# A change to a kernel

A Trainium2 kernel in Tile. Each change is traced through the code before it is run; then its result is given, and at the end why.

## The inputs

From the reference program:

~~~python
D_MODEL = 1024
BATCH = 1
SEQ = 256
DEPTH = 1
DEC_BATCH = 1
DEC_SEQ = 2048
PAST_LEN = 512
GRID_W = 64
MIX_W = D_MODEL
GROUP_W = MIX_W // 4
N_IN_BLOCKS = 10
D_FF = 4 * D_MODEL
EPS = 1e-6
F_MIN = 1e-30
ADA_CHUNKS = 6
CONV_K = 31
CONV_PAD = CONV_K // 2
GM_CHUNK = 128
GM_HEADS = 4
GM_HD = GROUP_W // GM_HEADS
HG_HEADS = 4
HG_DK = GROUP_W // HG_HEADS
HG_CHUNK = 64
S5_IN = 16
S5_GROUPS = GROUP_W // S5_IN
S5_P = 64
POS_BASE = 10000.0
kernel_name = 'hybrid_diffusion_ctx_prefix_step'
_first_inputs = setup_inputs
_narrow_inputs = setup_inputs
~~~

The reference program's inputs, by name, type and shape:

~~~text
x_prompt: float32 [1, 256, 1024]
x_sample: float32 [1, 2048, 1024]
state_hgrn: float32 [1, 1, 2, 4, 64, 64]
state_s5_re: float32 [1, 1, 2, 16, 64]
state_s5_im: float32 [1, 1, 2, 16, 64]
c: float32 [1, 1024]
c_ctx: float32 [1024]
norm1_g: float32 [1, 1024]
norm2_g: float32 [1, 1024]
ada_w: float32 [1, 1024, 6144]
ada_b: float32 [1, 6144]
w_in: float32 [1, 1024, 2560]
conv_w: float32 [1, 31, 256]
conv_b: float32 [1, 256]
conv_ln_g: float32 [1, 256]
conv_ln_b: float32 [1, 256]
gmlp_norm_g: float32 [1, 256]
gmlp_ws: float32 [1, 4, 128, 128]
gmlp_bs: float32 [1, 4, 128]
hgrn_lb_logits: float32 [2, 1, 256]
hgrn_norm_g: float32 [1, 256]
s5_a_re: float32 [1, 2, 16, 64]
s5_a_im: float32 [1, 2, 16, 64]
s5_log_dt: float32 [1, 2, 16]
s5_b_re: float32 [1, 2, 16, 64, 16]
s5_b_im: float32 [1, 2, 16, 64, 16]
s5_c_re: float32 [1, 2, 16, 16, 64]
s5_c_im: float32 [1, 2, 16, 16, 64]
s5_d: float32 [1, 256]
s5_glu_w: float32 [1, 256, 256]
s5_glu_b: float32 [1, 256]
w_out: float32 [1, 1024, 1024]
mlp_w1: float32 [1, 1024, 4096]
mlp_w2: float32 [1, 4096, 1024]
final_norm_g: float32 [1024]
~~~

## The kernel

This version passes the check below. Parts that the changes do not touch are left out, as marked.

~~~python
import math
from contextlib import ExitStack
import numpy as np
import concourse.bass as bass
import concourse.tile as tile
from concourse import mybir
from concourse._compat import with_exitstack
F32 = mybir.dt.float32
F32R = mybir.dt.float32r
I32 = mybir.dt.int32
AF = mybir.ActivationFunctionType
ALU = mybir.AluOpType
AX = mybir.AxisListType
PSUM = bass.MemoryType.PSUM
DRAM = bass.MemoryType.DRAM
D_MODEL = 1024
GW = 256
GRID_W = 64
EPS = 1e-6
F_MIN = 1e-30
CONV_K = 31
PAD = 15
HEADS = 4
DK = 64
S5G = 16
S5L = 8
CTX = 256
LAT = 2048
TOK = CTX + LAT
JC = CTX // S5L
JL = LAT // S5L
J = JC + JL
CH = 128
NCH = TOK // CH
TWO_PI = 2.0 * math.pi
BLOCKS = [(0, 256, 0)] + [(256 + 512 * i, 512, 1) for i in range(4)]
DEFER = (1, 3)
AHEAD = 2
X0 = 3132
ROT = ((0, 1, 2, 3), (0, 1))
P1_ORDER = [1, 2, 3, 4, 0]
class Carve:
    def __init__(self, tile_):
        self.t, self.end, self.tags, self.n = tile_, 0, {}, {}
    def tile(self, shape, dt, tag, name, bufs=1):
        size = int(np.prod(shape[1:]))
        if tag not in self.tags:
            self.tags[tag] = (self.end, size)
            self.end += size * bufs
        at, most = self.tags[tag]
        i = self.n[tag] = (self.n.get(tag, -1) + 1) % bufs
        assert size <= most and self.end <= self.t.shape[1]
        v = self.t[:, at + i * most:at + i * most + size]
        if len(shape) > 2:
            v = v.rearrange("p (a b) -> p a b", a=shape[1])
        return v
@with_exitstack
def trunk_kernel(ctx, tc, I, O):
    nc = tc.nc
    V, A, G, PE, SP = nc.vector, nc.scalar, nc.gpsimd, nc.tensor, nc.sync
    dram = ctx.enter_context(tc.tile_pool(name="dram", bufs=1, space=DRAM))
    cst = ctx.enter_context(tc.tile_pool(name="cst", bufs=1))
    wts = ctx.enter_context(tc.tile_pool(name="wts", bufs=1))
    act = ctx.enter_context(tc.tile_pool(name="act", bufs=1))
    psums = {}
    uid = [0]
    def nm(s):
        uid[0] += 1
        return f"{s}_{uid[0]}"
    def pg():
        return psums["g"].tile([128, 512], F32, tag="pg", name=nm("pg"))
    def pa():
        return psums["a"].tile([128, 512], F32, tag="pa", name=nm("pa"))
    def pb():
        return psums["b"].tile([128, 512], F32, tag="pb", name=nm("pb"))
    def pdd():
        return psums["d"].tile([128, 512], F32, tag="pd", name=nm("pd"))
    def psc():
        return psums["s"].tile([128, 1024], F32, tag="ps", name=nm("psc"))
    def f32(ap):
        return ap.bitcast(F32)
    def const(name, shape, src, dt=F32, pool=None, q=None):
        t = (pool or cst).tile(shape, dt, tag=name, name=name)
        (q or SP).dma_start(t, src)
        return t
    s5p = cst.tile([128, 3, 16], F32, tag="s5p", name="s5p")
    A.dma_start(s5p, I["s5_par"])
    cond = const("cond", [128, 8, 2], I["cond"], q=A)
    adab = const("adab", [128, 48], I["ada_b"], q=A)
    n1g = const("n1g", [128, 8], I["norm1_g"], q=A)
    sel = const("sel", [128, 2], I["sel"], q=A)
    lbl = const("lbl", [128, 4], I["hgrn_lb_logits"], q=A)
    ident = const("ident", [128, 128], I["ident"], q=A)
    ones = cst.tile([128, 128], F32, tag="ones", name="ones")
    V.memset(ones, 1.0)
    hones = cst.tile([128, 128], F32, tag="hones", name="hones")
    G.memset(hones, 0.0)
    G.memset(hones[0:64, 0:64], 1.0)
    G.memset(hones[64:128, 64:128], 1.0)
    hind = cst.tile([128, 2], F32, tag="hind", name="hind")
    V.tensor_copy(hind, hones[:, 0:128:64])
    epsb = cst.tile([128, 1], F32, tag="epsb", name="epsb")
    V.memset(epsb, EPS)
    lb = cst.tile([128, 4], F32, tag="lb", name="lb")
    omlb = cst.tile([128, 4], F32, tag="omlb", name="omlb")
    lbt = cst.tile([128, 4], F32, tag="lbt", name="lbt")
    def lower_bounds():
        V.tensor_tensor(lb, lbl, lbl, ALU.subtract)
        A.activation(lb, lb, AF.Exp)
        V.reciprocal(lbt, lb)
        V.tensor_tensor(lb, lb, lbt, ALU.mult)
        V.tensor_tensor(lb, lb, lb, ALU.subtract)
        V.tensor_scalar(omlb, lb, -1.0, 1.0, ALU.mult, ALU.add)
    nlo = [0]
    def wtile():
        return wts.tile([128, 2, 1024], F32R, tag="whl", name=nm("whl"), bufs=4)
    def split_unit(raw, pool_only, w=1024, every=3, t=None):
        t = t or wtile()
        hi, lo = t[:, 0, :], t[:, 1, :]
        A.activation(hi[:, :w], raw[:, :w], AF.Copy)
        nlo[0] += 1
        if pool_only or nlo[0] % every == 0:
            for h_ in (slice(0, 512), slice(512, w)):
                G.tensor_tensor(lo[:, h_], raw[:, h_], f32(hi[:, h_]), ALU.subtract)
        else:
            V.tensor_tensor(lo[:, :w], raw[:, :w], f32(hi[:, :w]), ALU.subtract)
        return hi, lo
    def load_unit(src, pool_only=True, every=3):
        raw = wts.tile([128, 1024], F32, tag="wraw", name=nm("wraw"), bufs=3)
        SP.dma_start(raw, src)
        return split_unit(raw, pool_only, every=every)
    kept = {}
    def kept_unit(name, i, pool_only=True, every=3, keep=True):
        t = wtile()
        if (name, i) in kept:
            SP.dma_start(f32(t), f32(kept[name, i]))
            return t[:, 0, :], t[:, 1, :]
        raw = wts.tile([128, 1024], F32, tag="wraw", name=nm("wraw"), bufs=3)
        SP.dma_start(raw, I[name][i])
        split_unit(raw, pool_only, every=every, t=t)
        kept[name, i] = dt_(f"{name}_hl{i}", [128, 2, 1024], F32R)
        SP.dma_start(f32(kept[name, i]), f32(t))
        return t[:, 0, :], t[:, 1, :]
    def gemm_cm(ps, n, unit, hs, ts=None):
        ts = ts or slice(0, n)
        hi, lo = unit
        for k in range(8):
            wh, wl = hi[:, k * 128:(k + 1) * 128], lo[:, k * 128:(k + 1) * 128]
            xh, xl = hs[k]
            PE.matmul(ps[:, :n], wh, xh[:, ts], start=k == 0, stop=False)
            PE.matmul(ps[:, :n], wh, xl[:, ts], start=False, stop=False)
            PE.matmul(ps[:, :n], wl, xh[:, ts], start=False, stop=k == 7)
    csil = cst.tile([128, 8, 2], F32, tag="csil", name="csil")
    A.activation(csil, cond, AF.Sigmoid)
    V.tensor_tensor(csil, csil, cond, ALU.mult)
    adaT = cst.tile([128, 48, 2], F32, tag="adaT", name="adaT")
    gs1 = cst.tile([128, 2, 8], F32, tag="gs1", name="gs1")
    gs2 = cst.tile([128, 2, 8], F32, tag="gs2", name="gs2")
    def dt_(name, shape, dt=F32):
        return dram.tile(shape, dt, tag=name, name=name)
    NB = len(BLOCKS)
    hD = [dt_(f"hD{b}", [2, 128, 8, BLOCKS[b][1]], F32R) for b in range(NB)]
    mixD = [dt_(f"mixD{b}", [128, 8, BLOCKS[b][1]]) for b in range(NB)]
    qD = [dt_(f"qD{b}", [128, 4, BLOCKS[b][1]]) for b in range(NB)]
    oD = [dt_(f"oD{b}", [128, 2, BLOCKS[b][1]]) for b in range(NB)]
    uD = [dt_(f"uD{b}", [128, 2, BLOCKS[b][1]]) for b in range(NB)]
    s5uD = [dt_("s5uDc", [CTX, GW]), dt_("s5uDl", [LAT, GW])]
    s5yD = [dt_("s5yDc", [CTX, GW]), dt_("s5yDl", [LAT, GW])]
    phcD = dt_("phcD", [128, 1024])
    smD = dt_("smD", [128, 72 * 16])
    kdD = dt_("kdD", [16, S5G, 15, 16])
    tabD = dt_("tabD", [S5G, 128, 640])
    def xblock(pool, b, bufs=1, w=None, halves=1, engs=None, pos=False):
        t0, n, _ = BLOCKS[b]
        x8 = pool.tile([128, 8, w or n], F32, tag="x8", name=nm("x8"), bufs=bufs)
        for h_ in range(halves):
            ks = slice(h_ * 8 // halves, (h_ + 1) * 8 // halves)
            SP.dma_start(x8[:, ks, :n], I["xT"][:, t0:t0 + n].rearrange("(k p) t -> p k t", p=128)[:, ks])
            if pos and h_ == 0:
                SP.dma_start(posr, I["pos_r"])
                SP.dma_start(posc, I["pos_c"])
        if b > 0:
            r0 = (t0 - CTX) // GRID_W
            nr = n // GRID_W
            for k in range(8):
                v = x8[:, k, :n].rearrange("p (r c) -> p r c", c=GRID_W)
                if k < 4:
                    p_ = posr[:, k, r0:r0 + nr].unsqueeze(2).to_broadcast([128, nr, GRID_W])
                else:
                    p_ = posc[:, k - 4, :].unsqueeze(1).to_broadcast([128, nr, GRID_W])
                (engs or (G, V))[k % len(engs or (G, V))].tensor_tensor(v, v, p_, ALU.add)
        return x8
    def rms_rstd(pool, x8, n, eng=None, ps=None, cols=False):
        acc = None
        for k in range(8):
            sq = pool.tile([128, x8.shape[2]], F32, tag="sq", name=nm("sq"), bufs=2)
            A.activation(sq[:, :n], x8[:, k, :n], AF.Square)
            if acc is None:
                acc = sq
            else:
                (eng or G).tensor_tensor(acc[:, :n], acc[:, :n], sq[:, :n], ALU.add)
        ps = ps or pa()
        if cols:
            return rstd_cols(acc, n, 1.0 / D_MODEL, ps)
        PE.matmul(ps[:, :n], ones, acc[:, :n], start=True, stop=True)
        return rstd_of(ps, n, 1.0 / D_MODEL)
    def rstd_sums(sq, n, ps, heads=1):
        ind = hind if heads > 1 else ones[:, 0:1]
        for i in range(n // 128):
            PE.matmul(ps[:, i * heads:(i + 1) * heads], sq[:, i * 128:(i + 1) * 128], ind, start=True, stop=True)
    def rstd_rows(n, scale, ps, heads=1, in_place=False, sums=None):
        m = n // 128
        r = act.tile([128, 8], F32, tag="rcol", name=nm("rcol"), bufs=2)[:, :m * heads]
        A.activation(r, ps[:, :m * heads] if sums is None else sums, AF.Sqrt, bias=epsb, scale=scale)
        V.reciprocal(r, r)
        for i in range(m):
            for h in range(heads):
                w = 128 // heads
                PE.matmul(ps[h * w:(h + 1) * w, i * 128:(i + 1) * 128],
                          r[:, i * heads + h:i * heads + h + 1].to_broadcast([128, w]), ident, start=True, stop=True)
        if in_place:
            return ps
        rstd = act.tile([128, 512], F32, tag="rstd", name=nm("rstd"), bufs=2)
        A.activation(rstd[:, :n], ps[:, :n], AF.Copy)
        return rstd
    def rstd_cols(sq, n, scale, ps, heads=1, in_place=False):
        rstd_sums(sq, n, ps, heads=heads)
        return rstd_rows(n, scale, ps, heads, in_place)
    def rstd_of(ps, n, scale, in_place=False):
        A.activation(ps[:, :n], ps[:, :n], AF.Sqrt, bias=epsb, scale=scale)
        rstd = ps if in_place else act.tile([128, 512], F32, tag="rstd", name=nm("rstd"), bufs=2)
        V.reciprocal(rstd[:, :n], ps[:, :n])
        return rstd
    def hl(pool, w=512):
        hi = pool.tile([128, w], F32R, tag="hi", name=nm("hi"))
        lo = pool.tile([128, w], F32R, tag="lo", name=nm("lo"))
        return hi, lo
    def modulate1(pool, hpool, x8, n, rstd, gain, shift, k, w=512, t=None):
        if t is None:
            t = pool.tile([128, w], F32, tag="hm", name=nm("hm"), bufs=2)
        V.scalar_tensor_tensor(t[:, :n], x8[:, k, :n], gain[:, k:k + 1], rstd[:, :n], ALU.mult, ALU.mult)
        hi, lo = hl(hpool, w)
        A.activation(hi[:, :n], t[:, :n], AF.Identity, bias=shift[:, k:k + 1])
        V.scalar_tensor_tensor(lo[:, :n], t[:, :n], shift[:, k:k + 1], f32(hi[:, :n]), ALU.add, ALU.subtract)
        return hi, lo
    def modulate(pool, hpool, x8, n, rstd, gain, shift, w=512, hms=None):
        return [modulate1(pool, hpool, x8, n, rstd, gain, shift, k, w, hms and hms[k % 2]) for k in range(8)]
    rt8 = cst.tile([128, 16], F32, tag="rt8", name="rt8")
    def s5_pack(pk):
        cut = lambda o, k: pk[:, 16 * o:16 * o + 16 * k]
        pw = {q: (cut(2 + i, 1), cut(3 + i, 1)) for i, q in ((0, 1), (2, 2), (4, 4))}
        pb = [cut(8 + 16 * i, 16).rearrange("p (g n) -> p g n", g=16) for i in range(2)]
        pc = [cut(40 + 16 * i, 16).rearrange("p (g n) -> p g n", g=16) for i in range(2)]
        return cut(0, 1), cut(1, 1), pw, pb, pc
    def cmul(eng, o, a, b, tmp):
        eng.tensor_tensor(o[0], a[0], b[0], ALU.mult)
        eng.tensor_tensor(tmp, a[1], b[1], ALU.mult)
        eng.tensor_tensor(o[0], o[0], tmp, ALU.subtract)
        eng.tensor_tensor(o[1], a[0], b[1], ALU.mult)
        eng.tensor_tensor(tmp, a[1], b[0], ALU.mult)
        eng.tensor_tensor(o[1], o[1], tmp, ALU.add)
    def s5_small(sp):
        def sm(tag, shape=(128, 16)):
            return sp.tile(list(shape), F32, tag=tag, name=nm(tag))
        are, aim, ldt = (s5p[:, i, :] for i in range(3))
        pk = sm("pk", (128, 72 * 16))
        cfr, cfi, pw, pb, pc = s5_pack(pk)
        def tt(o, a, b, op):
            V.tensor_tensor(o, a, b, op)
# ... lines 270 to 288 left out
        MAGIC = 12582912.0
# ... lines 290 to 292 left out
        def reduce_angle(r, th, kk):
            V.tensor_scalar(kk, th, 1.0 / TWO_PI, MAGIC, ALU.mult, ALU.add)
            V.tensor_scalar(kk, kk, MAGIC, None, ALU.subtract)
            V.scalar_tensor_tensor(r, kk, -C1, th, ALU.mult, ALU.add)
            V.scalar_tensor_tensor(r, kk, -C2, r, ALU.mult, ALU.add)
            V.scalar_tensor_tensor(r, kk, -C3, r, ALU.mult, ALU.add)
            V.tensor_scalar(r, r, 3.1415925, -3.1415925, ALU.min, ALU.max)
        def sincos(si, co, cm1, r):
            A.activation(si, r, AF.Sin)
            A.activation(cm1, r, AF.Sin, scale=0.5)
            V.scalar_tensor_tensor(cm1, cm1, -2.0, cm1, ALU.mult, ALU.mult)
            V.tensor_scalar(co, cm1, 1.0, None, ALU.add)
# ... lines 305 to 330 left out
        def csq(o, a):
            tt(o[0], a[0], a[0], ALU.mult)
            tt(t1, a[1], a[1], ALU.mult)
            tt(o[0], o[0], t1, ALU.subtract)
            V.scalar_tensor_tensor(o[1], a[0], 2.0, a[1], ALU.mult, ALU.mult)
# ... lines 336 to 355 left out
    def s5_tables(sp, scr, small):
        def sm(tag, shape=(128, 16)):
            return sp.tile(list(shape), F32, tag=tag, name=nm(tag))
# ... lines 359 to 383 left out
        def cm(o, a, br, bi, g_, n):
            t = [sm(x, (128, 512))[:, :2 * g_ * n].rearrange("p (r g n) -> p r g n", r=2, n=n) for x in ("tA", "tB")]
            for t_, b_ in zip(t, (br, bi)):
                V.tensor_tensor(t_, a, b_.unsqueeze(1).unsqueeze(3).to_broadcast([128, 2, g_, n]), ALU.mult)
            V.tensor_tensor(o[:, 0], t[0][:, 0], t[1][:, 1], ALU.subtract)
            V.tensor_tensor(o[:, 1], t[0][:, 1], t[1][:, 0], ALU.add)
        for q in range(4):
# ... lines 391 to 403 left out
            for ri in range(2):
# ... lines 405 to 407 left out
                ps = psums["t" if q < 2 else "u"].tile([128, 512], F32, tag="pt", name=nm("pt"))
# ... lines 409 to 422 left out
                for ri in range(2):
                    V.tensor_scalar(bz[lo_:hi_, ri, :, o_:o_ + 16], t[lo_:hi_, ri, 0:4, 0:16],
                                    -1.0 if ri else 1.0, None, ALU.mult)
            ks = sm("ks", (64, 4, 8, 16))
            ps = psums["t" if q < 2 else "u"].tile([128, 512], F32, tag="pt", name=nm("pt"))
            for j in range(4):
                for ri in range(2):
                    PE.matmul(ps[0:96, j * 128:(j + 1) * 128], bz[:, ri, j, :], t[:, ri, 4 + j, 0:128],
                              start=ri == 0, stop=ri == 1)
            pv = ps.rearrange("p (g d c) -> p g d c", g=4, d=8)
            A.activation(ks[0:16], pv[0:16], AF.Copy)
            A.activation(ks[32:48], pv[32:48, :, ::-1, :], AF.Copy)
            V.tensor_tensor(k0[:, gs, :], k0[:, gs, :], pv[64:80, :, 0, :], ALU.add)
            SP.dma_start(kdD[:, gs, 8:15, :], ks[0:16, :, 1:8, :])
            SP.dma_start(kdD[:, gs, 0:7, :], ks[32:48, :, 0:7, :])
            SP.dma_start(kdD[:, gs, 7, :], k0[:, gs, :])
    def s5_kernels():
        for s in range(8):
            SP.dma_start(tabD[:, 16 * s:16 * s + 16, 0:128].rearrange("g c f -> c g f"),
                         kdD[:, :, 7 - s:15 - s, :].rearrange("c g d o -> c g (d o)"))
    def ada_late(ap_):
        c32 = cond32(ap_)
        for q in range(16):
            aws = []
            for r in range(2):
                aw = ap_.tile([128, 4, 256], F32, tag="awt", name=nm("awt"), bufs=2)
                SP.dma_start(aw, I["ada_w1"][q, :, 4 * r:4 * r + 4, :])
                aws.append(aw)
            ada_unit(pb(), aws, c32, ap_, slice(16 + 2 * q, 18 + 2 * q), A)
            if q == 11:
                for c in range(2):
                    V.scalar_tensor_tensor(gs2[:, c, :], adaT[:, 32:40, c], 1.0, n2g, ALU.add, ALU.mult)
            yield
    tot = cst.tile([128, 4, NCH], F32, tag="tot", name="tot")
    def pass1_save(b, hs):
        n = BLOCKS[b][1]
        if b != P1_ORDER[-1]:
            for k in range(8):
                SP.dma_start(f32(hD[b][0, :, k, :]), f32(hs[k][0][:, :n]))
                SP.dma_start(f32(hD[b][1, :, k, :]), f32(hs[k][1][:, :n]))
    def pass1_h(b, xp, hp, pre):
        t0, n, c = BLOCKS[b]
        x8, rstd = pre
        hs = modulate(xp, hp, x8, n, rstd, gs1[:, c, :], adaT[:, 0:8, c])
        pass1_save(b, hs)
        return hs
    def pass1_x(b, xp):
        x8 = xblock(xp, b, w=512, halves=4)
        return x8, rms_rstd(xp, x8, BLOCKS[b][1], V)
    def gemm_tm(ps, w, xs, wh, wl, first, last):
        xh, xl = xs
        PE.matmul(ps[:, :w], xh, wh, start=first, stop=False)
        PE.matmul(ps[:, :w], xl, wh, start=False, stop=False)
        PE.matmul(ps[:, :w], xh, wl, start=False, stop=last)
    def t_out(b, i, ps, vt, p1):
        A.activation(vt[:, i, :], ps[:, 0:256], AF.Copy)
        st = p1.tile([128, 256], F32, tag="st", name=nm("st"), bufs=2)
        A.activation(st, ps[:, 256:512], AF.Copy)
        r0 = BLOCKS[b][0] + i * 128
        dst = s5uD[0][r0:r0 + 128, :] if b == 0 else s5uD[1][r0 - CTX:r0 - CTX + 128, :]
        SP.dma_start(dst, st)
    def vt_tile(p1):
        return p1.tile([128, 4, 256], F32, tag="vt", name=nm("vt"), bufs=2)
    def q_out(b, ps, p1):
        n = BLOCKS[b][1]
        qn = p1.tile([128, 512], F32, tag="qn", name=nm("qn"))
        A.activation(qn[:, :n], ps[:, :n], AF.Sigmoid)
        V.tensor_tensor(qn[:, :n], ps[:, :n], qn[:, :n], ALU.mult)
        return qn
    def f_tile(p1):
        return p1.tile([128, 1024], F32, tag="f", name=nm("f"), bufs=2)
    def f_out(b, h, ps, f):
        n = BLOCKS[b][1]
        v = f[:, (h % 2) * n:(h % 2 + 1) * n]
        A.activation(v, ps[:, :n], AF.Sigmoid)
        A.activation(v, v, AF.Identity, bias=lb[:, h:h + 1], scale=omlb[:, h:h + 1])
    def pass1_t(b, hs, p1):
        us = [kept_unit("w_p1t", i) for i in range(4)]
        vt = vt_tile(p1)
        for i in range(BLOCKS[b][1] // CH):
            ps = pg()
            for k in range(8):
                wh, wl = (x[:, (k % 2) * 512:(k % 2) * 512 + 512] for x in us[k // 2])
                gemm_tm(ps, 512, [x[:, i * 128:(i + 1) * 128] for x in hs[k]], wh, wl, k == 0, k == 7)
            t_out(b, i, ps, vt, p1)
        return vt
    def pass1_g(b, pair, hs, p1):
        n = BLOCKS[b][1]
        ps = pg()
        gemm_cm(ps, n, kept_unit("w_p1c", 3 * pair), hs)
        qn = q_out(b, ps, p1)
        f = f_tile(p1)
        for hh in range(2):
            ps = pg()
            gemm_cm(ps, n, kept_unit("w_p1c", 3 * pair + 1 + hh), hs)
            f_out(b, 2 * pair + hh, ps, f)
        return qn, f
    def cond32(rpool):
        c32 = rpool.tile([128, 8, 32], F32, tag="c32", name=nm("c32"))
        G.memset(c32, 0.0)
        G.tensor_copy(c32[:, :, 0:2], csil)
        return c32
    def ada_unit(pt, aws, c32, rpool, blocks, eng=None):
        for r in range(2):
            for j in range(4):
                PE.matmul(pt[32 * j:32 * j + 32, 0:256], c32[:, 4 * r + j, :], aws[r][:, j, :],
                          start=r == 0, stop=r == 1)
        row = rpool.tile([128, 256], F32, tag="row", name=nm("row"))
        A.activation(row, pt[:, 0:256], AF.Copy)
        for j in range(2):
            PE.matmul(pt[:, 256 + 2 * j:258 + 2 * j], row[:, j * 128:(j + 1) * 128], sel, start=True, stop=True)
        if eng is A:
            for j, o in enumerate(range(blocks.start, blocks.stop)):
                A.activation(adaT[:, o, :], pt[:, 256 + 2 * j:258 + 2 * j], AF.Identity, bias=adab[:, o:o + 1])
            return
        V.tensor_tensor(adaT[:, blocks, :], pt[:, 256:260].rearrange("p (j c) -> p j c", j=2),
                        adab[:, blocks].unsqueeze(2).to_broadcast([128, 2, 2]), ALU.add)
    def first_block(b, adap, xp, hp, p1):
        t0, n, c = BLOCKS[b]
        m = n // CH
        w = 512 + 2 * 128
        def load(k):
            aw = adap.tile([128, 8, 256], F32, tag="aw", name=nm("aw"), bufs=2)
            SP.dma_start(aw, I["ada_w0"][k])
            raw = wts.tile([128, 1024], F32, tag="wraw", name=nm("wraw"), bufs=3)
            SP.dma_start(raw[:, 0:512], I["w_p1t"][k // 2][:, (k % 2) * 512:(k % 2) * 512 + 512])
            SP.dma_start(raw[:, 512:w].rearrange("p (u f) -> p u f", u=2),
                         I["w_p1c"][0:2, :, k * 128:(k + 1) * 128].rearrange("u p f -> p u f"))
            return aw, raw
        c32 = cond32(adap)
        x8 = xblock(xp, b, w=512, halves=4, engs=(V, G, V), pos=True)
        loads = [load(k) for k in range(4)]
        yield
        ps = pg()
        for k in range(0, 8, 2):
            sq = [xp.tile([128, 512], F32, tag=tag, name=nm("sq"), bufs=2) for tag in ("sq", "hm")]
            for i in range(2):
                A.activation(sq[i][:, :n], x8[:, k + i, :n], AF.Square)
            V.tensor_tensor(sq[0][:, :n], sq[0][:, :n], sq[1][:, :n], ALU.add)
            PE.matmul(ps[:, :n], ones, sq[0][:, :n], start=k == 0, stop=k == 6)
        rstd = rstd_of(ps, n, 1.0 / D_MODEL)
        yield
        pts, pcs = None, None
        hs, ws_ = [], []
        def ready(k):
            aw, raw = loads[k]
            ada_unit(pa(), (aw[:, 0:4], aw[:, 4:8]), c32, adap, slice(k, k + 9, 8))
            V.scalar_tensor_tensor(gs1[:, :, k], adaT[:, 8 + k, :], 1.0, n1g[:, k:k + 1].to_broadcast([128, 2]),
                                   ALU.add, ALU.mult)
            hs.append(modulate1(xp, hp, x8, n, rstd, gs1[:, c, :], adaT[:, 0:8, c], k))
            ws_.append(split_unit(raw, True, w))
        ready(0)
        for k in range(8):
            if k < 7:
                ready(k + 1)
            hi, lo = ws_[k]
            if k == 0:
                pts = [psums["w"].tile([128, 512], F32, tag="pw", name=nm("pw")) for _ in range(m - 1)] + [pg()]
                pcs = [pg(), pg()]
            for i in range(m):
                gemm_tm(pts[i], 512, [x[:, i * 128:(i + 1) * 128] for x in hs[k]], hi[:, 0:512], lo[:, 0:512],
                        k == 0, k == 7)
            for i in range(2):
                ws = slice(512 + 128 * i, 640 + 128 * i)
                PE.matmul(pcs[i][:, :n], hi[:, ws], hs[k][0][:, :n], start=k == 0, stop=False)
                PE.matmul(pcs[i][:, :n], hi[:, ws], hs[k][1][:, :n], start=False, stop=False)
                PE.matmul(pcs[i][:, :n], lo[:, ws], hs[k][0][:, :n], start=False, stop=k == 7)
            if k + 4 < 8:
                loads.append(load(k + 4))
        state0.append((b, pts, pcs, hs, p1))
    state0 = []
    def first_out():
        b, pts, pcs, hs, p1 = state0[0]
        m, n = len(pts), BLOCKS[b][1]
        pass1_save(b, hs)
        vt = vt_tile(p1)
        qn = q_out(b, pcs[0], p1)
        f = f_tile(p1)
        f_out(b, 0, pcs[1], f)
        for i in (m - 1,) + tuple(range(m - 1)):
            t_out(b, i, pts[i], vt, p1)
        ps = pg()
        gemm_cm(ps, n, kept_unit("w_p1c", 2), hs)
        f_out(b, 1, ps, f)
        first.extend((hs, vt, (qn, f)))
    first = []
    def hgrn_local(b, pair, qn, f, vt, p1, qz, Sx, masks_):
        t0, n, c = BLOCKS[b]
        n2 = 2 * n
        m = n // CH
        m2 = 2 * m
        c0 = t0 // CH
        def w(tag):
            return p1.tile([128, 1024], F32, tag=tag, name=nm(tag), bufs=2)
        kt, q, at = w("kt"), w("q"), w("at")
        f = f[:, :n2]
        for hh in range(2):
# ... lines 620 to 623 left out
        al = p1.tile([128, 256], F32, tag="al", name=nm("al"), bufs=2)
        def score(sc, i, z, c, x):
            for j in range(128 // c):
                s_, t_ = (slice(i * 128 + c * r, i * 128 + c * r + c) for r in (j, j ^ x))
                PE.matmul(sc[c * j:c * j + c, c * i:c * i + c], kt[:, s_], z[:, t_], start=True, stop=True)
        def blocks(sc, c):
            return sc[:, :c * m2].rearrange("p (m t) -> p m t", t=c)
# ... lines 631 to 637 left out
        tnx = p1.tile([128, 768], F32, tag="tnx", name=nm("tnx"), bufs=2)
        a3 = at[:, :n2].rearrange("p (m t) -> p m t", t=128)
        for lv in range(7):
            cs = 1 << lv
            mm = n2 // (2 * cs)
            def v4(t, lo_, hi_, half):
                return t[lo_:hi_, :n2].rearrange("p (m two c) -> p m two c", two=2, c=cs)[:, :, half, :]
            tv = tcur.rearrange("p (m two) -> p m two", two=2)
            def tb(lo_, hi_, half):
                return tv[lo_:hi_, :, half:half + 1].to_broadcast([64, mm, cs])
            if lv < len(qz):
                z = qz[lv]
            else:
                z = p1.tile([128, 1024], F32, tag="qzr", name=nm("qzr"), bufs=2)
# ... lines 652 to 657 left out
            for hh in range(2):
                for i in range(hh * m, hh * m + m):
                    score(sc, i, z, max(32, cs), lv >= 5)
                hs_ = slice(hh * hm, hh * hm + hm)
                for eng, lo_, hi_, half in ((V, 0, 64, 0), (G, 64, 128, 1)):
# ... lines 663 to 665 left out
            V.tensor_tensor(v4(q, 64, 128, 0), v4(q, 64, 128, 0), tb(64, 128, 1), ALU.mult)
            if lv == 6:
                V.tensor_tensor(tot[:, 2 * pair:2 * pair + 2, c0:c0 + m],
                                tv[:, :, 0].rearrange("p (h m) -> p h m", h=2),
                                tv[:, :, 1].rearrange("p (h m) -> p h m", h=2), ALU.mult)
            else:
                nxt = tnx[:, 512 * (lv % 2):512 * (lv % 2) + mm]
                V.tensor_tensor(nxt, tv[:, :, 0], tv[:, :, 1], ALU.mult)
                tcur = nxt
            if lv >= 5:
                for o_ in range(0, 128, cs):
                    x_ = o_ ^ cs
                    A.activation(a3[o_:o_ + cs, :, x_:x_ + cs], blocks(sc, cs)[o_:o_ + cs], AF.Copy)
            else:
                V.copy_predicated(blocks(al, 32), masks_[:, lv, :].unsqueeze(1).to_broadcast([128, m2, 32]),
                                  blocks(sc, 32))
            if lv == 4:
                for o_ in range(0, 128, 32):
                    A.activation(a3[o_:o_ + 32, :, o_:o_ + 32], blocks(al, 32)[o_:o_ + 32], AF.Copy)
# ... lines 685 to 691 left out
        for i in range(m):
            for hh in range(2):
                h = 2 * pair + hh
                PE.matmul(po[hh * 64:hh * 64 + 64, i * 128:i * 128 + 128], vt[:, i, h * 64:h * 64 + 64],
                          at[:, hh * n + i * 128:hh * n + i * 128 + 128], start=True, stop=True)
        ol = at
        A.activation(ol[:, :n], po[:, :n], AF.Copy)
        SP.dma_start(oD[b][:, pair, :], ol[:, :n])
        for hh in range(2):
            h = 2 * pair + hh
            for i in range(m):
                o_ = 512 + (hh * m + i) * 64
                PE.matmul(po[:, o_:o_ + 64], kt[:, hh * n + i * 128:hh * n + i * 128 + 128],
                          vt[:, i, h * 64:h * 64 + 64], start=True, stop=True)
        pd = po[:, 512:512 + m2 * 64].rearrange("p (h m v) -> p h m v", h=2, v=64)
        St, i0 = (Sx[0], 0) if b == 0 else (Sx[1], c0 - CTX // CH)
# ... lines 708 to 731 left out
    def s5_io(sp):
        s0 = sp.tile([128, 2, 16], F32, tag="s0", name="s0")
        SP.dma_start(s0[:, 0, :], I["state_s5_re"])
        SP.dma_start(s0[:, 1, :], I["state_s5_im"])
        return s0
    def s5_ctx(sp, phc, rtc):
        def w(tag):
            return sp.tile([128, 16, JC], F32, tag=tag, name=nm(tag))
        u = w("u")
        pu = pdd()
        for q in range(4):
            zc = sp.tile([JC, 8, 64], F32, tag="zc", name=nm("zc"), bufs=2)
            SP.dma_start(zc, s5uD[0][:, 64 * q:64 * q + 64].rearrange("(j s) c -> j s c", s=8))
            uc = sp.tile([JC, 4, 128], F32, tag="uc", name=nm("uc"))
# ... lines 746 to 752 left out
        for q in range(4):
            ta = sp.tile([128, 4, 256], F32, tag="ta", name=nm("ta"), bufs=2)
            SP.dma_start(ta, tabD[4 * q:4 * q + 4, :, 128:384].rearrange("g p f -> p g f"))
            for gq in range(4):
                g = 4 * q + gq
                for ri in range(2):
                    PE.matmul(pds[ri][:, g * JC:(g + 1) * JC], ta[:, gq, 128 * ri:128 * ri + 128], u[:, g, :],
                              start=True, stop=True)
        d = [w("dr"), w("di")]
        for ri in range(2):
# ... lines 763 to 766 left out
        def rot(eng, a):
            m = [w(f"m{i}") for i in range(4)]
            for o, x, y_ in ((m[0], a[0], phc[0]), (m[1], a[1], phc[1]), (m[2], a[1], phc[0]), (m[3], a[0], phc[1])):
                eng.tensor_tensor(o, x, y_, ALU.mult)
            return m
# ... lines 772 to 781 left out
        so = sp.tile([128, 2, 16], F32, tag="so", name="so")
# ... lines 783 to 793 left out
        py = pdd()
        for q in range(4):
            tb = sp.tile([128, 4, 384], F32, tag="tb", name=nm("tb"), bufs=2)
# ... lines 797 to 802 left out
        for qh in range(2):
            yc = sp.tile([128, 4, 256], F32, tag="ta", name=nm("yc"), bufs=2)
# ... lines 805 to 812 left out
    def s5_lat(sp, s0):
        pk = sp.tile([128, 72 * 16], F32, tag="pk", name="pk2")
        SP.dma_start(pk, smD)
        _, _, _, pb, pc = s5_pack(pk)
        for q in range(4):
            cs = slice(64 * q, 64 * q + 64)
            zl = sp.tile([128, 2, 8, 64], F32, tag="zl", name=nm("zl"))
            for a in range(2):
                SP.dma_start(zl[:, a], s5uD[1][1024 * a:1024 * a + 1024, cs].rearrange("(j s) c -> j s c", s=8))
            ul = sp.tile([128, 2, 4, 128], F32, tag="ul", name=nm("ul"))
# ... lines 823 to 825 left out
            yl = sp.tile([128, 2, 8, 64], F32, tag="yl", name=nm("yl"))
            for gq in range(4):
                g = 4 * q + gq
                def w(tag, bufs=2):
                    return sp.tile([128, JL], F32, tag=tag, name=nm(tag), bufs=bufs)
                tab = sp.tile([128, 640], F32, tag="tab", name=nm("tab"), bufs=2)
                SP.dma_start(tab, tabD[g])
                ph = sp.tile([128, 2, JL], F32, tag="ph", name=nm("ph"), bufs=2)
                v = [ph[:, ri, :].rearrange("p (a b) -> p a b", a=16) for ri in range(2)]
                cmul(G, v, [x[:, g, :].unsqueeze(1).to_broadcast([128, 16, 16]) for x in pb],
                     [x[:, g, :].unsqueeze(2).to_broadcast([128, 16, 16]) for x in pc],
                     sp.tile([128, 16, 16], F32, tag="tC", name=nm("tC")))
# ... lines 838 to 843 left out
                for ri in range(2):
                    PE.matmul(ps[:, JL * ri:JL * ri + JL], tab[:, 128 + 128 * ri:256 + 128 * ri], u,
                              start=True, stop=True)
                d2 = sp.tile([128, 2, JL], F32, tag="d", name=nm("d"), bufs=2)
                pv = ps.rearrange("p (r j) -> p r j", r=2)
# ... lines 849 to 851 left out
                def rot(a, dve):
                    m = [w(f"m{i}", 1 if i < 3 else 2) for i in range(4)]
                    for i, (x, y_) in enumerate(((0, pr), (1, pi), (1, pr), (0, pi))):
                        (V if i in dve else G).tensor_tensor(m[i], a[:, x, :], y_, ALU.mult)
                    return m
# ... lines 857 to 859 left out
                gg = sp.tile([128, 2, JL], F32, tag="d", name=nm("gg"), bufs=2)
# ... lines 861 to 864 left out
                sq = sp.tile([128, 2, JL], F32, tag="d", name=nm("sq"), bufs=2)
                hh = sp.tile([128, 2, JL], F32, tag="hh", name=nm("hh"), bufs=2)
# ... lines 867 to 873 left out
                for a in range(2):
                    as_ = slice(128 * a, 128 * a + 128)
                    PE.matmul(ps[:, as_], u[:, as_], tab[:, 0:128], start=True, stop=False)
                    PE.matmul(ps[:, as_], hh[:, 0, as_], tab[:, 384:512], start=False, stop=False)
                    PE.matmul(ps[:, as_], hh[:, 1, as_], tab[:, 512:640], start=False, stop=True)
                A.activation(yl[:, :, :, 16 * gq:16 * gq + 16],
                             ps[:, :JL].rearrange("j (a s c) -> j a s c", a=2, s=8), AF.Copy)
# ... lines 881 to 883 left out
    def s5_out(b, sp):
        t0, n, _ = BLOCKS[b]
        yt = sp.tile([128, n // 128, 256], F32, tag="ytk", name=nm("ytk"))
# ... lines 887 to 889 left out
        for hf in range(2):
# ... lines 891 to 893 left out
            y = sp.tile([128, n], F32, tag=f"yo{hf}", name=nm("yo"))
            A.activation(y[:, :n], ps[:, :n], AF.Copy)
            t = sp.tile([128, n], F32, tag="gt", name=nm("gt"))
# ... lines 897 to 901 left out
            V.tensor_tensor(y[:, :n], y[:, :n], t[:, :n], ALU.mult)
            yc.append(y)
        for hf in range(2):
            ps = pb()
            for k in range(2):
                PE.matmul(ps[:, :n], gluw[:, k, hf * 128:hf * 128 + 128], yc[k][:, :n], start=k == 0, stop=k == 1)
            sg = sp.tile([128, n], F32, tag="gt", name=nm("sgd"))
# ... lines 909 to 911 left out
    def pass2(b, p2, hp, hs, Sx, gates, gmg, gmw, gmb):
# ... lines 913 to 915 left out
        if hs is None:
            hs = []
            for k in range(8):
                hi, lo = hl(hp)
                SP.dma_start(f32(hi[:, :n]), f32(hD[b][0, :, k, :]))
                SP.dma_start(f32(lo[:, :n]), f32(hD[b][1, :, k, :]))
                hs.append((hi, lo))
        def w(tag, bufs=1):
            return p2.tile([128, 512], F32, tag=tag, name=nm(tag), bufs=bufs)
# ... lines 925 to 936 left out
        vraw = p2.tile([128, 4, 256], F32, tag="vraw", name=nm("vraw"), bufs=1)
        sr = p2.tile([128, 16], F32, tag="sr", name=nm("sr"))
# ... lines 939 to 955 left out
        for pair in range(2):
# ... lines 957 to 961 left out
            for i in range(m):
                for hh in range(2):
                    h = 2 * pair + hh
                    PE.matmul(psv[hh * 64:hh * 64 + 64, i * 128:i * 128 + 128],
                              vraw[:, i, h * 64:h * 64 + 64], gmw[:, h, :], start=True, stop=True)
            sv = w("uv", 2)
            V.tensor_tensor(sv[:, :n].rearrange("p (m t) -> p m t", t=128),
# ... lines 969 to 973 left out
        for pair in range(2):
# ... lines 975 to 978 left out
            V.tensor_tensor(sg[:, :n], pz[:, :n], sg[:, :n], ALU.mult)
            gates.append((b, pair, p2, sg, Sx))
            yield
    def hgrn_out(b, pair, p2, sg, Sx):
# ... lines 983 to 985 left out
        def w(tag, bufs=1):
            return p2.tile([128, 512], F32, tag=tag, name=nm(tag), bufs=bufs)
# ... lines 988 to 993 left out
        for i in range(m):
            for hh in range(2):
                PE.matmul(po[hh * 64:hh * 64 + 64, i * 128:i * 128 + 128], St[:, 2 * pair + hh, i0 + i + 1, :],
                          qe[hh][:, i * 128:i * 128 + 128], start=True, stop=True)
        V.tensor_tensor(ol[:, :n], po[:, :n], ol[:, :n], ALU.add)
        sq = w("ws", 2)
        A.activation(sq[:, :n], ol[:, :n], AF.Square)
        pn = pa()
        PE.matmul(pn[:, :n], hones, sq[:, :n], start=True, stop=True)
        rstd = rstd_of(pn, n, 1.0 / DK, True)
        V.scalar_tensor_tensor(ol[:, :n], ol[:, :n], hgg[:, pair:pair + 1], rstd[:, :n], ALU.mult, ALU.mult)
        G.tensor_tensor(ol[:, :n], ol[:, :n], sg[:, :n], ALU.mult)
        SP.dma_start(mixD[b][:, 4 + pair, :], ol[:, :n])
    def conv(b, p2):
        t0, n, c = BLOCKS[b]
        u2 = p2.tile([128, 2, n + 2 * PAD], F32, tag="u2", name=nm("u2"), bufs=1)
# ... lines 1010 to 1018 left out
        def w(tag, bufs=1):
            return p2.tile([128, n], F32, tag=tag, name=nm(tag), bufs=bufs)
# ... lines 1021 to 1029 left out
        ps = pb()
        PE.matmul(ps[:, :n], ones, s[:, :n], start=True, stop=True)
        sq = [w("ct", 2), w("ct", 2)]
        for i in range(2):
# ... lines 1034 to 1036 left out
        ps = pb()
        PE.matmul(ps[:, :n], ones, sq[0][:, :n], start=True, stop=True)
        rstd = rstd_of(ps, n, 1.0 / GW, True)
        for i in range(2):
            V.tensor_tensor(acc[i][:, :n], acc[i][:, :n], rstd[:, :n], ALU.mult)
# ... lines 1042 to 1046 left out
    def tmp(p3, n):
        return p3.tile([128, n], F32, tag="t", name=nm("t"), bufs=4)
    def mix_out(b, p3, hp, tick, sqp=None, w=None):
        t0, n, c = BLOCKS[b]
        x8 = xblock(p3, b, p3_bufs[n])
        hs = []
        for k in range(8):
# ... lines 1054 to 1057 left out
            V.tensor_tensor(lo[:, :n], mx, f32(hi[:, :n]), ALU.subtract)
            hs.append((hi, lo))
        for o in range(8):
            ps = pg()
# ... lines 1062 to 1065 left out
        return x8, rms_rstd(sqp or p3, x8, n, V if sqp else G, cols=b == 0)
    def mlp_in(b, x8, rstd, p3, hp, hms=None):
        n, c = BLOCKS[b][1:]
        return modulate(p3, hp, x8, n, rstd, gs2[:, c, :], adaT[:, 24:32, c], n, hms)
    def mlp_up(b, quart, h2, p3, hp, tick):
        n = BLOCKS[b][1]
        fs = []
        for f in range(8):
# ... lines 1074 to 1080 left out
            V.tensor_tensor(lo, r, f32(hi), ALU.subtract)
            fs.append((hi, lo))
            tick()
        return fs
    def mlp_down(b, quart, fs, x8, tick, os=range(8), ts=None):
        t0, n, c = BLOCKS[b]
        ts = ts or slice(0, n)
        n = ts.stop - ts.start
        for o in os:
            ps = pg()
            gemm_cm(ps, n, load_unit(I["mlp_w2"][o, quart], False, 2 if ts.start or n < BLOCKS[b][1] else 3), fs, ts)
            V.scalar_tensor_tensor(x8[:, o, ts], ps[:, :n], adaT[:, 40 + o, c:c + 1], x8[:, o, ts],
                                   ALU.mult, ALU.add)
            tick()
    def final(b, x8, p3, ts=None):
        t0 = BLOCKS[b][0]
        ts = ts or slice(0, BLOCKS[b][1])
        n = ts.stop - ts.start
        xs = x8[:, :, ts]
        rstd = rms_rstd(p3, xs, n, V if b == NB - 1 else G)
        for o in range(8):
            eng = V
            eng.scalar_tensor_tensor(xs[:, o, :], xs[:, o, :], fng[:, o:o + 1], rstd[:, :n], ALU.mult, ALU.mult)
            (A if b == NB - 1 and o % 2 else SP).dma_start(
                O["yT"][o * 128:(o + 1) * 128, t0 + ts.start:t0 + ts.stop], xs[:, o, :])
    p3_bufs = {256: 1, 512: 2}
    posr = cst.tile([128, 4, 32], F32, tag="posr", name="posr")
    posc = cst.tile([128, 4, 64], F32, tag="posc", name="posc")
    n2g = cst.tile([128, 8], F32, tag="n2g", name="n2g")
    fng = cst.tile([128, 8], F32, tag="fng", name="fng")
    cvw = cst.tile([128, 2, 31], F32, tag="cvw", name="cvw")
    cvb = cst.tile([128, 2], F32, tag="cvb", name="cvb")
    lng = cst.tile([128, 2], F32, tag="lng", name="lng")
    lnb = cst.tile([128, 2], F32, tag="lnb", name="lnb")
    hgg = cst.tile([128, 2], F32, tag="hgg", name="hgg")
    glub = cst.tile([128, 2], F32, tag="glub", name="glub")
    def more_consts():
        for t, src in ((n2g, I["norm2_g"]),
                       (fng, I["final_norm_g"]),
                       (cvw, I["conv_w"]),
                       (cvb, I["conv_b"]),
                       (lng, I["conv_ln_g"]),
                       (lnb, I["conv_ln_b"]),
                       (hgg, I["hgrn_norm_g"]),
                       (glub, I["s5_glu_b"])):
            SP.dma_start(t, src)
    def pool(stack, name, bufs=1, side="left"):
        return stack.enter_context(tc.tile_pool(name=name, bufs=bufs, side=side))
    def psum(stack, **banks):
        for key, n in banks.items():
            psums[key] = stack.enter_context(tc.tile_pool(name=nm("ps" + key), bufs=n, space=PSUM))
    def run(gen):
        for _ in gen:
            pass
    def step(gen, k=1):
        for _ in range(k):
            next(gen, None)
    psum(ctx, g=3, a=1)
    edge = pool(ctx, "edge", side="right").tile([128, 8], F32, tag="edge", name="edge")
    G.memset(edge, 0.0)
    e2 = ExitStack()
    spool = pool(e2, "spool", side="right")
    scr = spool.tile([128, 2, 2304], F32, tag="Sl", name="scr")
    hp = None
    with ExitStack() as e1:
        p1a = pool(e1, "p1a")
        es = ExitStack()
        s5s = pool(es, "s5s")
        s5t = pool(es, "s5t")
        psum(es, t=1)
        with ExitStack() as ea:
            psum(ea, w=3)
            adap = pool(ea, "adap")
            hp = pool(e2, "hp", 8, side="right")
            ex = ExitStack()
            xp = pool(ex, "xp", side="right")
            start = first_block(P1_ORDER[0], adap, xp, hp, p1a)
            step(start, 1)
            small = s5_small(s5s)
            more_consts()
            run(start)
            lower_bounds()
            first_out()
        hs, vt, gates = first
        with ExitStack() as e:
            psum(e, u=3)
            s5_tables(s5t, scr, small)
        es.close()
        psum(e1, s=2)
        Sx = [spool.tile([128, 4, 4, 64], F32, tag="Sc", name="Sc"),
              spool.tile([128, 4, LAT // CH + 2, 64], F32, tag="Sl", name="Sl")]
        pre = pass1_x(P1_ORDER[1], xp)
        state = [hs, vt, pre]
        def prep(i):
            b, pair = P1_ORDER[i // 2], i % 2
            if i == 0:
                g_ = gates
            else:
                if pair == 0:
                    state[1] = pass1_t(b, state[0], p1a)
                g_ = pass1_g(b, pair, state[0], p1a)
            vt = state[1]
            if pair == 1 and i // 2 + 1 < NB:
                state[0] = pass1_h(P1_ORDER[i // 2 + 1], xp, hp, state[2])
                if i // 2 + 2 < NB:
                    state[2] = pass1_x(P1_ORDER[i // 2 + 2], xp)
                else:
                    ex.close()
            return g_ + (vt,)
        ready = [prep(0), prep(1)]
        p1 = pool(e1, "p1")
        masks_ = p1.tile([128, 5, 32], I32, tag="masks", name="masks")
        for o_ in range(0, 128, 32):
            SP.dma_start(masks_[o_:o_ + 32], I["masks"][o_:o_ + 32, :, o_:o_ + 32])
        qz = [p1.tile([128, 1024], F32, tag=f"qz{lv}", name=f"qz{lv}") for lv in range(3)]
        for z in qz:
            G.memset(z, 0.0)
        prev = None
        for i in range(2 * NB):
            cur = hgrn_local(P1_ORDER[i // 2], i % 2, *ready[i], p1, qz, Sx, masks_)
            for _ in range(5):
                step(cur)
                if prev:
                    step(prev)
            prev = cur
            if i == 0:
                s5_kernels()
            if i + 2 < 2 * NB:
                ready.append(prep(i + 2))
        run(prev)
        hs = state[0]
        p2 = pool(e2, "p2", side="right")
        gm = [const("gmg", [128, 256], I["gmlp_norm_g"], F32, p2, SP),
              const("gmw", [128, 4, 128], I["gmlp_ws"], F32, p2, SP),
              const("gmb", [128, 2, 128], I["gmlp_bs"], F32, p2, SP)]
        def all2():
            gates = []
            for b in P1_ORDER[-1:] + P1_ORDER[:-1]:
                for i, _ in enumerate(pass2(b, p2, hp, hs if b == P1_ORDER[-1] else None, Sx, gates, *gm)):
                    if i in DEFER and b != P1_ORDER[-1]:
                        hgrn_out(*gates.pop(0))
                    yield
            for g_ in gates:
                hgrn_out(*g_)
        second = all2()
        step(second, 2)
    lcst = pool(ctx, "lcst")
    x0p = pool(ctx, "x0p")
    def x0():
        return Carve(x0p.tile([128, X0], F32, tag="x0", name=nm("x0")))
    gluw = lcst.tile([128, 2, 256], F32, tag="gluw", name="gluw")
    hgrn_states(Sx)
    e3 = ExitStack()
    psum(e3, b=1, d=3)
    sk = pool(e3, "sk")
    phc = sk.tile([128, 2, 16, JC], F32, tag="phc", name="phc")
    SP.dma_start(phc.rearrange("p r g j -> p (r g j)"), phcD)
    phc = [phc[:, 0], phc[:, 1]]
    rtc = sk.tile([128, 16, JC], F32, tag="rtc", name="rtc")
    s0 = s5_io(sk)
    V.tensor_copy(rtc, rt8.unsqueeze(2).to_broadcast([128, 16, JC]))
    V.memset(rtc[:, :, 0:1], 0.0)
    late = ada_late(pool(e3, "adal"))
    def s5_all():
        cv0 = so0 = x0()
        with ExitStack() as e:
            yield from s5_ctx(pool(e, "s5c"), phc, rtc)
        SP.dma_start(gluw, I["s5_glu_w"])
        s5_out(0, so0)
        yield
        conv(0, cv0)
        yield
        with ExitStack() as e:
            yield from s5_lat(pool(e, "s5l"), s0)
# ... lines 1255 to 1266 left out
    def tick():
        nt[0] += 1
        if nt[0] % 3 == 0:
            step(s5)
            step(late)
    def none():
        pass
    class Sq:
        def tile(self, shape, dt, tag, name, bufs):
            return p2.tile([128, 512], F32, tag="uv", name=name, bufs=2)
    x8, rstd = mix_out(0, x0(), hp, tick, Sq(), 512)
    e2.close()
    e4 = ExitStack()
    h30 = pool(e4, "h30", 19, side="right")
    p30 = pool(e4, "p30", side="right")
    cv1 = pool(e4, "cv1", side="right")
    hms = cv1.tile([128, 2, 512 + 2 * PAD], F32, tag="u2", name="hms")
    h2 = mlp_in(0, x8, rstd, p30, h30, [hms[:, i, 0:256] for i in range(2)])
# ... lines 1285 to 1295 left out
    pad = pool(e5, "pad").tile([128, 112], F32, tag="pad", name="pad")
# ... lines 1297 to 1303 left out
    e4.close()
    h3b = pool(e5, "h3b", 11, side="right")
    so = pool(e5, "so", side="right")
    for b in range(1, NB):
        x8, h2 = nxt
# ... lines 1309 to 1328 left out
def _layout(x):
    f = np.float32
    c = {}
    A = lambda n: np.asarray(x[n])
# ... lines 1333 to 1335 left out
    def chan(v, k):
        return v.reshape(k, 128).T
# ... lines 1338 to 1345 left out
    def unit(cols):
        return cols.reshape(8, 128, 128).transpose(1, 0, 2).reshape(128, 1024)
    av, ag, gu, gv, hq, hi, hg, hff, hfb, su = (w[:, i] for i in range(10))
    half = lambda v, i: v[:, i * 128:(i + 1) * 128]
    hd = lambda v, i: v[:, i * 64:(i + 1) * 64]
    fg = [unit(np.concatenate([hd(hff, h), hd(hfb, h)], 1)) for h in range(4)]
    c["w_p1c"] = np.stack([unit(half(hq, 0)), fg[0], fg[1], unit(half(hq, 1)), fg[2], fg[3]])
    c["w_p1t"] = np.concatenate([hi, su], 1).reshape(4, 2, 128, 512).transpose(0, 2, 1, 3).reshape(4, 128, 1024)
    c["w_p2c"] = np.stack([unit(half(v, i)) for v in (av, ag, gu, hg) for i in range(2)])
    c["w_p2t"] = gv.reshape(2, 4, 128, 256).transpose(0, 2, 1, 3).reshape(2, 128, 1024)
# ... lines 1356 to 1378 left out
    c["sel"] = np.tile(np.eye(32, 2, dtype=f), (4, 1))
    s, t = np.arange(128)[:, None], np.arange(128)[None, :]
    lv = np.zeros((128, 128), np.int32)
    for i in range(7):
        lv[((s >> i) != (t >> i)) & ((s >> (i + 1)) == (t >> (i + 1)))] = i + 1
    c["masks"] = np.stack([(lv == i + 1).astype(np.int32) for i in range(5)], 1)
    freq = np.exp(f(-math.log(10000.0)) * np.arange(256, dtype=f) / f(256))
    def table(n):
        a = np.arange(n, dtype=f)[:, None] * freq
        v = np.concatenate([np.sin(a), np.cos(a)], 1).T
        return v.reshape(4, 128, n).transpose(1, 0, 2)
# ... lines 1390 to 1392 left out
_OUTS = {"yT": (1024, TOK), "hgrn": (128, 4, 64), "s5_re": (128, 16), "s5_im": (128, 16)}
def kernel(**inputs):
# ... lines 1395 to 1398 left out
    arrays, I, O = {}, {}, {}
    for name, a in laid.items():
        arrays[f"in_{name}_dram"] = a
        I[name] = nc.dram_tensor(f"in_{name}_dram", a.shape, mybir.dt.from_np(a.dtype), kind="ExternalInput").ap()
    for name, shape in _OUTS.items():
        O[name] = nc.dram_tensor(f"out_{name}_dram", shape, F32, kind="ExternalOutput").ap()
    with tile.TileContext(nc, schedule_with_timeline_sim=True) as tc:
        trunk_kernel(tc, I, O)
    r = _run(nc, [arrays], core_ids=[0]).results[0]
# ... lines 1408 to 1414 left out
~~~

## The check

Each version is built for the chip and then run in the instruction-level simulator with its race detector on. The run must end, and the outputs must be finite and agree with the reference within bounds. A version can fail by a data race, a semaphore race, a deadlock, NaN or inf, wrong values, a read of memory that it has not written, or a refusal by the build. The simulator fills memory that was never written with NaN and refuses most reads of bytes that still belong to an earlier tile. Tile gives a tile its slot at its first write; tiles of one tag take their slots in the order in which the code first writes them, while other ready work may be reordered; a deadlock over slots is found when the kernel is built. The race detector takes semaphore waits and drains, with what follows from them, as order. Queue order serves between TensorE's matmuls and transposes, except in the row-tile case below; on another engine it does not order a compute instruction's write after an earlier compute instruction's read, whatever the distance. It also counts as data races, when nothing orders them, two engines on one PSUM bank and 32-partition quadrant, reads included; two matmuls from different row tiles of one tiling mode into one bank and quadrant; and two Pool instructions in which different Q7 cores both read or both write the same 16 partitions, the cores being counted from each operand's start partition. A wait on an engine's compute instruction covers its earlier compute instructions. Most reads of SBUF or PSUM bytes last written under another tensor's name are refused, padding included.

## Change 1, to the kernel above

~~~diff
--- before.py
+++ after.py
@@ -466,8 +466,8 @@
         hs = modulate(xp, hp, x8, n, rstd, gs1[:, c, :], adaT[:, 0:8, c])
         pass1_save(b, hs)
         return hs
-    def pass1_x(b, xp):
-        x8 = xblock(xp, b, w=512, halves=4)
+    def pass1_x(b, xp, xq):
+        x8 = xblock(xq, b, w=512, halves=4)
         return x8, rms_rstd(xp, x8, BLOCKS[b][1], V)
     def gemm_tm(ps, w, xs, wh, wl, first, last):
         xh, xl = xs
@@ -1169,30 +1169,33 @@
         psum(e1, s=2)
         Sx = [spool.tile([128, 4, 4, 64], F32, tag="Sc", name="Sc"),
               spool.tile([128, 4, LAT // CH + 2, 64], F32, tag="Sl", name="Sl")]
-        pre = pass1_x(P1_ORDER[1], xp)
+        xqs = [pool(ex, "xq", side="right"), xp]
+        pre = pass1_x(P1_ORDER[1], xp, xqs[0])
         state = [hs, vt, pre]
+        early = []
         def prep(i):
             b, pair = P1_ORDER[i // 2], i % 2
             if i == 0:
                 g_ = gates
             else:
                 if pair == 0:
-                    state[1] = pass1_t(b, state[0], p1a)
+                    state[1] = early.pop() if early else pass1_t(b, state[0], p1a)
                 g_ = pass1_g(b, pair, state[0], p1a)
             vt = state[1]
             if pair == 1 and i // 2 + 1 < NB:
                 state[0] = pass1_h(P1_ORDER[i // 2 + 1], xp, hp, state[2])
                 if i // 2 + 2 < NB:
-                    state[2] = pass1_x(P1_ORDER[i // 2 + 2], xp)
+                    state[2] = pass1_x(P1_ORDER[i // 2 + 2], xp, xqs[(i // 2 + 1) % 2])
                 else:
                     ex.close()
             return g_ + (vt,)
         ready = [prep(0), prep(1)]
+        early.append(pass1_t(P1_ORDER[1], state[0], p1a))
         p1 = pool(e1, "p1")
         masks_ = p1.tile([128, 5, 32], I32, tag="masks", name="masks")
         for o_ in range(0, 128, 32):
             SP.dma_start(masks_[o_:o_ + 32], I["masks"][o_:o_ + 32, :, o_:o_ + 32])
-        qz = [p1.tile([128, 1024], F32, tag=f"qz{lv}", name=f"qz{lv}") for lv in range(3)]
+        qz = [wts.tile([128, 1024], F32, tag="wraw", name=f"qz{lv}", bufs=3) for lv in range(3)]
         for z in qz:
             G.memset(z, 0.0)
         prev = None
~~~

### Trace

1. The hunks, in order.
   - `pass1_x` takes a further pool `xq`. Its `x8` tile (tag "x8", [128, 8, 512] F32, 16384 bytes per partition) comes from there, while "sq" stays in `xp`.
   - A pool `xq` is opened on `ex`, right side, after `xp`. The list `xqs` alternates the two pools by block.
   - A list `early` is added. `prep` at pair 0 takes its `vt` from there if it is not empty.
   - After `ready = [prep(0), prep(1)]`, `pass1_t(P1_ORDER[1], ...)` is issued. It touches `vt`, `st`, `whl`, `wraw`, the `pg` banks and `s5uD[1]`.
   - The three `qz` tiles leave `p1` (own tags `qz0..2`, 12288 bytes) and become tiles of `wts`, tag "wraw", bufs=3.

2. Pool alternation for `x8`. P1_ORDER is [1, 2, 3, 4, 0].
   - `pre` loads block 2 into `xqs[0]` = xq. At i=1, `pass1_h` consumes it and block 3 goes to `xqs[(0+1)%2]` = xp. At i=3 block 4 goes to `xqs[0]`, and at i=5 block 0 goes to `xqs[1]`. At i=7 `pass1_h` of block 0 is issued and then `ex.close()` runs.
   - Could block 3's tile overwrite a live one in xp? The previous xp "x8" is that of `first_block`, whose last readers are the `modulate1` calls of `ready(k)`, all earlier in the code. Block 4's tile in xq follows block 2's, consumed at i=1.
   - Block 0 writes only `[:, ks, :n]` with n=256, and `rms_rstd` and `modulate1` read `:n`, so no unwritten columns are read. This part closes.

3. Stack order of the right side. It holds edge, spool, hp, xp and now xq. `ex` closes xq before xp, and `p2` is opened on the right only after the loop. `p1` goes on the left. Nesting is kept.

4. Early `vt`.
   - `vt_tile` has bufs=2. The first tile is that of `first_out` (block 1) and the second is the early one (block 2). The third is asked for in `prep(4)`, called at i=2, after `hgrn_local` 0 and 1 were created. `cur` is stepped five times at its own trip and five at the next, so block 1's last users (pair 1, i=1) also get their second five steps at i=2, before `prep(4)`.
   - `state[0]` at the early call is what `prep(1)` set through `pass1_h(P1_ORDER[1], ...)`, so `hs` belongs to block 2. `t_out` writes rows of `s5uD[1]` from `r0 - CTX`, the same rows as before.
   - `early.pop()` happens in `prep(2)`, and the list is empty afterwards. In `prep(2)`, `vt = state[1]` is block 2's tile. `prep(1)` returned block 1's `vt` already. The data flow is right.

5. Space, since the change adds 16384 and removes 12288 bytes. Per partition, during the loop, from the printed tiles: cst 4916, wts 4·8192 + 3·4096 = 45056, act 64 + 4096 = 4160, p1a 8192 + 2048 + 2048 + 8192 = 20480, p1 without qz 24576 + 2048 + 6144 + 8192 + 640 = 41600, edge 32, spool 4096 + 18432 = 22528, hp 8·4096 = 32768, xp 16384 + 4096 + 4096 = 24576, xq 16384.
   - The sum is 212500. The Trainium skill's SBUF page gives about 208 KiB usable, which is 212992. So a few hundred bytes are left, less some rounding of small tiles (about 270 if each is rounded to 32 bytes).
   - Lines of `hgrn_local` are left out, and a further p1 tile there could overflow. The printed lines do fit, so a refusal for space is possible but not shown.

6. The "wraw" tag. Its three slots serve in turn:
   - eight tiles of `first_block`'s `load(k)`;
   - one for `kept_unit("w_p1c", 2)` in `first_out`;
   - three for `w_p1c` 3, 4, 5 in `prep(1)`;
   - four for `w_p1t` 0..3 in the early `pass1_t`.

   Then come `qz[0]`, `qz[1]`, `qz[2]`, first written by `G.memset(z, 0.0)`. Each earlier tile is released after its split (the `A.activation` and the subtract), so the memsets get slots. From there all three slots hold `qz`.

7. How long does `qz` hold them? `hgrn_local(..., p1, qz, Sx, masks_)` is called for i = 0..9. In each, `z = qz[lv]` for lv 0, 1, 2, and `score` reads `z[:, t_]` as the moving operand. So each `qz` tile is live until the `hgrn_local` of i=9.

8. Does any later code ask for a "wraw" tile while `qz` is live? `kept_unit` skips it only if `(name, i) in kept`.
   - After the early `pass1_t`, `kept` holds `w_p1t` 0..3 and `w_p1c` 2, 3, 4, 5. That is why the early call was moved ahead: otherwise `w_p1t` would need raw tiles.
   - `w_p1c` 0 and 1 remain to be checked. `first_block` loads pieces of them by `I["w_p1c"][0:2, :, k * 128:(k + 1) * 128]` and splits them with `split_unit(raw, True, w)`, which makes no entry in `kept`. `first_out` keeps only unit 2, and `prep(0)` returns `gates` without `pass1_g`.
   - So neither (`w_p1c`, 0) nor (`w_p1c`, 1) is in `kept`.

9. The first trip that needs them is i=0: `ready.append(prep(2))`, with b=2, pair=0.
   - `pass1_g` calls `kept_unit("w_p1c", 0)` and then `kept_unit("w_p1c", 1)`. Each runs `raw = wts.tile(... tag="wraw" ..., bufs=3)` and `SP.dma_start(raw, I[name][i])`.
   - That first write needs a slot of "wraw". All three belong to `qz`, and a slot is released only after all accessors of its tile, including those of `hgrn_local` 2 to 9.

10. Can those accessors run without the raw tile? `hgrn_local` of i=2 receives `qn, f` from `prep(2)`. That `qn` is made by `q_out` from the `gemm_cm` whose weights are the unit split from the waiting raw tile, and `f`'s first half comes from unit 1.
    - The lines that build `kt` from `f` are left out. But `f = f[:, :n2]` is what the function gets, and it has no other source for the gates of its scores.
    - The score matmuls of i=2 read `kt` and `z`, so they wait for that unit. Raw unit 0 waits for a release of `qz`, `qz` waits for the scores of i=2, and those wait for the unit. The cycle does not depend on timing.

11. Could reordering break it? Tiles of one tag get their slots in code order, and `qz` comes before this raw tile. Even the opposite order would be of no use to `hgrn_local` 0, whose `qz` precedes. No fourth slot exists, because bufs=3 is used everywhere for this tag.

12. Weighing. Pool alternation, the early `vt` and nesting close. Space is tight yet fits in the printed lines. The slot cycle between `qz` and the raw tiles of `w_p1c` 0 and 1 is met on every schedule, when the build allocates slots. The forecast is a deadlock found at build, with a space refusal as the lesser possibility.

Verdict before the run: it deadlocks (chance of passing: 3 in 100).

### Result

The version deadlocked.

~~~text
DeadlockException: Deadlock detected!
Tile x8_462_3739 (needed by I-3740, InstDMACopy from kernel.py::178) is waiting for a slot of tag 'x8' of pool 'xp' (bufs=1); all of that tag's slots are held by x8_260_1495.
Tile wraw_301_1930 (needed by I-1931, InstDMACopy from kernel.py::139) is waiting for a slot of tag 'wraw' of pool 'wts' (bufs=3); all of that tag's slots are held by qz0_1693, qz1_1694, qz2_1695.
Tile hi_337_2503 (needed by I-2505, InstActivation from kernel.py::243) is waiting for a slot of tag 'hi' of pool 'hp' (bufs=8); all of that tag's slots are held by hi_237_1433, hi_240_1439, hi_243_1445, hi_246_1451, hi_249_1457, hi_252_1463, hi_255_1469, hi_258_1475.
Tile hm_342_2513 (needed by I-2514, InstTensorScalarPtr from kernel.py::241) is waiting for a slot of tag 'hm' of pool 'xp' (bufs=2); all of that tag's slots are held by hm_336_2501, hm_339_2507.
Tile qzr_383_2837 (needed by I-2838, InstMemset from kernel.py::652) is waiting for a slot of tag 'qzr' of pool 'p1' (bufs=2); all of that tag's slots are held by qzr_376_2651, qzr_380_2745.
If the tiles on a line above must be live at the same time, raise bufs= for their tag or give some of them another tag.
  line 1408, in kernel: with tile.TileContext(nc, schedule_with_timeline_sim=True) as tc:
~~~

## Trying a fix

Steps 8 to 10 found it: wraw_301_1930 is the raw tile of `w_p1c` 0, and qz0_1693, qz1_1694, qz2_1695 hold all three "wraw" slots. A repair must put units 0 and 1 into `kept` before `qz`; own slots for `qz` would overrun step 5's space.

~~~diff
--- before.py
+++ after.py
@@ -1192,4 +1192,6 @@
         ready = [prep(0), prep(1)]
         early.append(pass1_t(P1_ORDER[1], state[0], p1a))
+        for u in range(2):
+            kept_unit("w_p1c", u)
         p1 = pool(e1, "p1")
         masks_ = p1.tile([128, 5, 32], I32, tag="masks", name="masks")
~~~

With `w_p1t` 0 to 3 and `w_p1c` 0 to 5 all in `kept`, no `prep` in the loop asks for a "wraw" tile. The two added units use existing "wraw" and "whl" slots, freed after the split and the store, and add no SBUF space. The other waiting tiles in the message look downstream of this cycle. The remaining risk is the few hundred bytes of step 5, should left-out lines take more, or a second fault hidden so far. Chance of passing: 83 in 100.

The patched version passed the check.

The run confirms that keeping units 0 and 1 early breaks the cycle and that the space fits; the patched version was not run on a chip. The patch cures the fault: units 0 and 1 are still loaded raw and split once each, now ahead of `qz`, and `prep(2)` reads them back from `kept`. "Must" is too strong: a raw tile under another tag whose slots still turn over would also break the cycle, though a new slot of 4096 bytes would not fit in the few hundred bytes of step 5. `first_block`, which already splits these pieces, is another place to mend.

## Why change 1 failed

The deciding rule, that tiles of one tag share its slots and that a cycle of waits for them is found at build, comes from the check's text and the message. Before the change `qz` had tags of its own in `p1`, so the "wraw" slots kept turning over and a unit missing from `kept` could still be loaded inside the loop.

On a chip. The build stops while the instructions are being ordered, so no program exists and nothing reaches a chip.

The trace in hindsight. The forecast was right, and steps 8 to 10 decided it. Step 8's account of what `kept` holds after the early `pass1_t` is right. Recounted, the tags of step 6 give 8 + 1 + 3 + 4 = 16 raw tiles, and the sum of step 5 is 212500.

Step 11 is wrong that the opposite order would be of no use: raw tiles of units 0 and 1 that take their slots before `qz` free them after their splits, as in the patched version. Its conclusion stands because the code's order puts `qz` first.

Step 10 leaned on left-out lines for how `kt` is built from `f`. Step 5 left unseen `p1` tiles open; the patched version, with the same pools, settles that the space fits. Its pass also bears out that the message's other waits followed from this cycle.

To carry over. When long-lived tiles are moved into a rotating tag that they fill completely, list every later request for that tag while they live, and check each cache that is meant to avoid such a request for entries that were never made.
